# A change to a kernel

A Trainium2 kernel in Tile for eight cores. Each change is traced through the code before it is run; then its result is given, and at the end why.

## The inputs

From the reference program:

~~~python
D_MODEL = 2048
BATCH = 1
SEQ = 256
DEPTH = 1
N_META = 16
N_HEADS = 16
HEAD_DIM = 128
D_ATTN = N_HEADS * HEAD_DIM
KV_RANK = 256
IDX_HEADS = 8
IDX_DIM = 64
TOPK_MAX = 256
POOL_WINDOWS = (2, 4, 8, 16)
N_POOL_GROUPS = 4
D_POOL = D_MODEL // 2
POOL_GROUP = D_POOL // N_POOL_GROUPS
D_FF = 4 * D_MODEL
Q_BLOCK = 128
EPS = 1e-6
SPLIT_SIZES = (D_ATTN, KV_RANK, IDX_HEADS * IDX_DIM, IDX_DIM, IDX_HEADS, D_POOL, D_MODEL, D_MODEL)
N_IN = sum(SPLIT_SIZES)
kernel_name = "hybrid_dsa_multiscale_pool_gated"
_drawn_inputs = setup_float32
def setup_float32(seed: int = 0) -> dict:
    key = jax.random.key(0)
    ks = jax.random.split(key, 17)
    f32 = jnp.float32
    def nrm(k, shape, fan_in):
        return jax.random.normal(k, shape, f32) * (fan_in ** -0.5)
    def gain(k, shape):
        return 1.0 + 0.02 * jax.random.normal(k, shape, f32)
    return {
        "x": jax.random.normal(ks[0], (BATCH, SEQ, D_MODEL), f32),
        "meta_tokens": jax.random.normal(ks[1], (N_META, D_MODEL), f32),
        "norm_mix_g": gain(ks[2], (DEPTH, D_MODEL)),
        "w_in": nrm(ks[3], (DEPTH, D_MODEL, N_IN), D_MODEL),
        "kv_norm_g": gain(ks[4], (DEPTH, KV_RANK)),
        "idx_k_norm_g": gain(ks[5], (DEPTH, IDX_DIM)),
        "w_uk": nrm(ks[6], (DEPTH, N_HEADS, KV_RANK, HEAD_DIM), KV_RANK),
        "w_uv": nrm(ks[7], (DEPTH, N_HEADS, KV_RANK, HEAD_DIM), KV_RANK),
        "w_attn_o": nrm(ks[8], (DEPTH, D_ATTN, D_MODEL), D_ATTN),
        "w_pool": nrm(ks[9], (DEPTH, N_POOL_GROUPS, POOL_GROUP, POOL_GROUP), POOL_GROUP),
        "pool_scale": gain(ks[10], (DEPTH, D_POOL)),
        "w_pool_o": nrm(ks[11], (DEPTH, D_POOL, D_MODEL), D_POOL),
        "w_out": nrm(ks[12], (DEPTH, D_MODEL, D_MODEL), D_MODEL),
        "norm_mlp_g": gain(ks[13], (DEPTH, D_MODEL)),
        "w_mlp_in": nrm(ks[14], (DEPTH, D_MODEL, D_FF), D_MODEL),
        "w_mlp_out": nrm(ks[15], (DEPTH, D_FF, D_MODEL), D_FF),
        "final_norm_g": gain(ks[16], (D_MODEL,)),
    }
def setup_float32(seed=0):
    import zlib
    import numpy as np
    out = dict(_drawn_inputs(seed))
    spreads = {}
    factors = {'norm_mix_g': 3.267,
     'kv_norm_g': 8.0,
     'idx_k_norm_g': 4.654,
     'pool_scale': 18.448,
     'norm_mlp_g': 10.769,
     'final_norm_g': 8.441}
    for name, (base, spread) in spreads.items():
        noise = np.random.default_rng([zlib.crc32(name.encode()), seed]).standard_normal(out[name].shape)
        drawn = base * np.exp(spread * noise) if base else spread * noise
        out[name] = __import__('jax').numpy.asarray(drawn.astype(out[name].dtype))
    for name, factor in factors.items():
        out[name] = (out[name] * factor).astype(out[name].dtype)
    return out
def setup_inputs():
    return {k: jnp.asarray(v).astype(jnp.bfloat16) for k, v in setup_float32(0).items()}
~~~

## The kernel

This version passes the check below.

~~~python
from contextlib import ExitStack
from concourse import mybir
import concourse.bass as bass
from concourse.alu_op_type import AluOpType as A
BF = mybir.dt.bfloat16
F32 = mybir.dt.float32
FR = mybir.dt.float32r
AF = mybir.ActivationFunctionType
AX = mybir.AxisListType
ET = mybir.EngineType
EPS = 1e-6
NT = 272
BIG = 3e38
KT = ((0, 128), (128, 128), (256, 16))
def input_shard_spec():
    m = ("core_a", "core_b", "hbm")
    return {
        "w_uk": (None, m, None, None),
        "w_uv": (None, m, None, None),
        "w_attn_o": (None, None, m),
        "w_pool_o": (None, None, m),
        "w_out": (None, None, m),
        "w_mlp_in": (None, None, m),
        "w_mlp_out": (None, m, None),
    }
def kernel(tc, ins, outs):
    nc = tc.nc
    V, S, G, T = nc.vector, nc.scalar, nc.gpsimd, nc.tensor
    groups = [list(range(8))]
    pid = nc.partition_id()
    order = {ET.PE, ET.Activation, ET.DVE, ET.Pool, ET.SP}
    with tc.sbuf_pool(name="sb", bufs=1) as sb, tc.psum_pool(name="ps", bufs=1) as ps, \
            tc.manual_schedule(engines=order):
        def tile(shape, dt, name, **kw):
            return sb.tile(list(shape), dt, name=name, **kw)
        W8 = dict(tag="w8", bufs=7)
        T4 = dict(tag="t4", bufs=13)
        F1 = dict(tag="f1", bufs=5)
        T9 = dict(tag="t9", bufs=2)
        F2 = dict(tag="f2", bufs=4)
        def acc(name):
            return ps.tile([128, 512], F32, name=name, tag="acc", bufs=6)
        def trp(name):
            return ps.tile([128, 1024], BF, name=name, tag="tr", bufs=2)
        def acb(name):
            return ps.tile([128, 1024], BF, name=name, tag="acc", bufs=6)
        def hold(d, *after):
            for a in after:
                tc.add_manual_dep(d.ins, a.ins.name, mybir.DependencyInfo(
                    mybir.DependencyClass.Sync, mybir.DependencyReason.SCHED_ONLY), reason="hold")
        wd = []
        def wdma(out, in_, free=False):
            i = nc.sync.dma_start(out=out, in_=in_)
            if len(wd) >= 4 and not free:
                tc.add_manual_dep(
                    i.ins, wd[-4].ins.name,
                    mybir.DependencyInfo(mybir.DependencyClass.Sync, mybir.DependencyReason.SCHED_ONLY),
                    reason="throttle")
            if not free:
                wd.append(i)
            return i
        xa = tile([128, 2048], BF, "xa", **T4)
        xb = tile([128, 2048], BF, "xb", **T4)
        xm = tile([16, 2048], BF, "xm", **T4)
        xm8 = tile([128, 256], BF, "xm8")
        gs = tile([16, 128], BF, "gs")
        gs2 = tile([27, 128], BF, "gs2")
        gf = tile([128, 256], BF, "gf")
        S.dma_start(out=xa[16:128, :], in_=ins["x"][0, 0:112, :])
        S.dma_start(out=xb[:], in_=ins["x"][0, 112:240, :])
        nc.sync.dma_start(out=xa[0:16, :], in_=ins["meta_tokens"][:, :])
        nc.sync.dma_start(out=gs[:], in_=ins["norm_mix_g"][0].rearrange("(k p) -> k p", p=128))
        nc.sync.dma_start(out=xm[:], in_=ins["x"][0, 240:256, :])
        win = ins["w_in"][0].rearrange("(k p) n -> p k n", p=128)
        def load_win(name, off, n):
            t = tile([128, 16, n], BF, name, **(W8 if n == 256 else T4))
            w = 4 if n == 256 else 8
            for k in range(0, 16, w):
                wdma(t[:, k:k + w, :], win[:, k:k + w, bass.ds(pid * n + off, n)])
            return t
        wsh = tile([128, 16, 128], BF, "wsh", **T4)
        for k in range(0, 16, 4):
            wdma(wsh[:, k:k + 4, :], win[:, k:k + 4, bass.ds(pid * 128 + 2048, 128)], True)
        nc.sync.dma_start(out=xm8[:], in_=ins["x"][0, 240:256, :].rearrange("t (c f) -> (t c) f", f=256))
        wq = tile([128, 16, 256], BF, "wq", **W8)
        wga = tile([128, 16, 256], BF, "wga", **W8)
        wgb = tile([128, 16, 256], BF, "wgb", **W8)
        wuk = tile([128, 2, 2, 128], BF, "wuk")
        wuv = tile([128, 2, 2, 128], BF, "wuv")
        def win_part(t, off, k, free=False, kw=4):
            return wdma(t[:, k:k + kw, :], win[:, k:k + kw, bass.ds(pid * 256 + off, 256)], free)
        for k in range(0, 8, 4):
            win_part(wq, 0, k, True)
        win_part(wq, 0, 8, True, 3)
        nc.sync.dma_start(out=gs2[0:16, :], in_=ins["norm_mlp_g"][0].rearrange("(k p) -> k p", p=128))
        nc.sync.dma_start(out=gs2[16:18, :], in_=ins["kv_norm_g"][0].rearrange("(k p) -> k p", p=128))
        nc.sync.dma_start(out=gs2[18:19, 0:64], in_=ins["idx_k_norm_g"][:, :])
        nc.sync.dma_start(out=gs2[18:19, 64:128], in_=ins["idx_k_norm_g"][:, :])
        nc.sync.dma_start(out=gs2[19:27, :], in_=ins["pool_scale"][0].rearrange("(k p) -> k p", p=128))
        junkw = tile([128, 512], BF, "junkw")
        V.memset(junkw[:], 0.0)
        def dum(n):
            p = acc("dum")
            for _ in range(n):
                T.matmul(p[:, 0:512], lhsT=junkw[:, 0:128], rhs=junkw[:], start=True, stop=True)
        dum(7)
        zer = tile([128, 128], F32, "zer")
        G.memset(zer[:], 0.0)
        idf = tile([128, 128], F32, "idf")
        G.affine_select(out=idf[:], in_=zer[:], pattern=[[-1, 128]], compare_op=A.not_equal,
                        fill=1.0, base=0, channel_multiplier=1)
        identf = idf[:]
        ident = tile([128, 128], BF, "ident")
        V.tensor_copy(out=ident[:], in_=identf)
        identr = tile([128, 128], FR, "identr")
        V.tensor_copy(out=identr[:], in_=identf)
        onesf = tile([128, 1], F32, "onesf")
        V.memset(onesf[:], 1.0)
        onesr = tile([128, 2], FR, "onesr")
        V.tensor_copy(out=onesr[:], in_=onesf[:].to_broadcast([128, 2]))
        onesb = tile([128, 1], BF, "onesb")
        V.memset(onesb[:], 1.0)
        epsc = tile([128, 1], F32, "epsc")
        V.memset(epsc[:], EPS)
        mhalf = tile([128, 1], F32, "mhalf")
        V.memset(mhalf[:], -0.5)
        ss = tile([128, 3], F32, "ss")
        V.memset(ss[:], 1.0)
        ccol = tile([128, 3], F32, "ccol")
        V.memset(ccol[:], 1.0)
        warm = tile([128, 1], F32, "warm")
        S.activation(out=warm[:], in_=onesf[:], func=AF.Tanh)
        D8 = tile([128, 16], F32, "D8")
        V.tensor_reduce(out=D8[:], in_=identf.rearrange("p (t c) -> p t c", c=8), axis=AX.X, op=A.add)
        D32 = tile([128, 32], F32, "D32")
        V.tensor_reduce(out=D32[:], in_=identf.rearrange("p (e q) -> p q e", q=32), axis=AX.X, op=A.add)
        D16 = tile([128, 16], F32, "D16")
        V.tensor_reduce(out=D16[:], in_=identf.rearrange("p (e q) -> p q e", q=16), axis=AX.X, op=A.add)
        C0 = tile([32, 384], F32, "C0")
        C1 = tile([32, 384], F32, "C1")
        G.memset(C0[:], BIG)
        E0 = tile([72, 2, 128], F32, "E0")
        for par in range(2):
            G.affine_select(out=E0[64:72, par, :], in_=zer[64:72, 0:128], pattern=[[-2, 4], [0, 32]],
                            compare_op=A.not_equal, fill=1.0, base=-par, channel_multiplier=1)
        E = tile([72, 2, 128], FR, "E")
        G.tensor_copy(out=E[64:72], in_=E0[64:72])
        G.affine_select(out=C1[:], in_=C0[:], pattern=[[-1, 384]], compare_op=A.is_ge, fill=-BIG,
                        base=128 + 112, channel_multiplier=1)
        G.affine_select(out=C1[:], in_=C1[:], pattern=[[0, 384]], compare_op=A.is_ge, fill=-BIG,
                        base=-16, channel_multiplier=1)
        G.affine_select(out=C0[:], in_=C0[:], pattern=[[-1, 384]], compare_op=A.is_ge, fill=-BIG,
                        base=128, channel_multiplier=1)
        cT = tile([128, 2, 384], BF, "cT")
        V.memset(cT[:, :, NT:384], 0.0)
        pe = tile([128, 4, 384], BF, "pe")
        V.memset(pe[:, :, NT:384], 0.0)
        def pw(out, t):
            G.tensor_tensor(out=out, in0=t, in1=mhalf[0:t.shape[0], :].to_broadcast([t.shape[0], t.shape[1]]), op=A.pow)
        gp = trp("gp")
        T.transpose(gp[:, 0:16], gs[:], ident[0:16, 0:16])
        gmix = tile([128, 16], F32, "gmix")
        V.tensor_copy(out=gmix[:], in_=gp[:, 0:16])
        zT = tile([128, 2, 8, 128], BF, "zT", **T4)
        junk = zT[:].rearrange("p j f t -> p (j f t)")
        xT = tile([128, 16, NT], BF, "xT", **T9)
        sm8 = tile([128, 1], F32, "sm8")
        def xtr(xt, o, k0):
            p = acb(f"xt{o}{k0}")
            for k in range(4):
                T.transpose(p[:, k * 128:(k + 1) * 128], xt[:, (k0 + k) * 128:(k0 + k + 1) * 128], ident[:])
            return p
        def xev(p, o, k0, act):
            if act:
                for k in range(4):
                    S.activation(out=xT[:, k0 + k, o:o + 128], in_=p[:, k * 128:(k + 1) * 128], func=AF.Copy,
                                 scale=gmix[:, k0 + k:k0 + k + 1])
            else:
                V.tensor_tensor(out=xT[:, k0:k0 + 4, o:o + 128], in0=p[:, 0:512].rearrange("p (k t) -> p k t", k=4),
                                in1=gmix[:, k0:k0 + 4].unsqueeze(2).to_broadcast([128, 4, 128]), op=A.mult)
        ps_ = [xtr(xa, 0, k) for k in range(0, 16, 4)]
        xev(ps_[0], 0, 0, False)
        xev(ps_[1], 0, 4, False)
        xev(ps_[2], 0, 8, True)
        xev(ps_[3], 0, 12, True)
        p0 = xtr(xb, 128, 0)
        xev(p0, 128, 0, False)
        p = trp("xtm")
        for k in range(16):
            T.transpose(p[:, k * 16:k * 16 + 16], xm[:, k * 128:(k + 1) * 128], ident[0:16, 0:16])
        V.tensor_tensor(out=xT[:, :, 256:NT], in0=p[:, 0:256].rearrange("p (k t) -> p k t", k=16),
                        in1=gmix[:].unsqueeze(2).to_broadcast([128, 16, 16]), op=A.mult)
        ps_ = [xtr(xb, 128, k) for k in range(4, 16, 4)]
        xev(ps_[0], 128, 4, False)
        xev(ps_[1], 128, 8, False)
        xev(ps_[2], 128, 12, True)
        V.tensor_tensor(out=C1[:], in0=C1[:], in1=C0[:], op=A.max)
        qg = tile([128, 8, 32], FR, "qg")
        kcg = tile([128, 8, 34], FR, "kcg")
        kg = tile([64, 8, 34], FR, "kg")
        kgf = kg[:].rearrange("p r t -> p (r t)")
        cg = tile([128, 8, 2, 34], BF, "cg")
        first = ExitStack()
        cc = first.enter_context(tc.collective(replica_groups=groups, sems=3, shared_outs=[t[:] for t in (qg, kcg, kg, cg)]))
        TB4 = tile([128, 4, 144], F32, "TB4")
        for g in range(4):
            w = 2 << g
            G.memset(TB4[:, g], 1.0 / w)
            G.affine_select(out=TB4[:, g], in_=TB4[:, g], pattern=[[1, 144]], compare_op=A.is_ge, fill=0.0,
                            base=0, channel_multiplier=-1)
            G.affine_select(out=TB4[:, g], in_=TB4[:, g], pattern=[[-1, 144]], compare_op=A.is_ge, fill=0.0,
                            base=w - 1, channel_multiplier=1)
            G.affine_select(out=TB4[:, g], in_=TB4[:, g], pattern=[[1, 144]], compare_op=A.not_equal, fill=1.0 / w - 1.0,
                            base=0, channel_multiplier=-1)
        def row_of(dst, cols, parts, dlo=0):
            for i, (o, n) in enumerate(KT):
                T.matmul(dst[0:parts, o:o + n], lhsT=cols[0:n, i:i + 1].to_broadcast([n, parts]), rhs=identr[0:n, 0:n],
                         start=True, stop=True)
        GKV, GIDX, GPS = 16, 18, 19
        mk = tile([128, 2, NT], BF, "mk")
        yt = tile([128, 8, 32], BF, "yt")
        y2 = tile([128, 8, 8, 32], BF, "y2", **T4)
        og = [tile([128, 8, 256], BF, f"og{h}", **T4) for h in range(2)]
        mg = [tile([128, 8, 256], BF, f"mg{h}", **T4) for h in range(2)]
        hg = [tile([128, 8, 256], BF, f"hg{h}", **T4) for h in range(2)]
        h2 = tile([128, 2, 256], BF, "h2")
        hsq = tile([128, 2, 256], BF, "hsq")
        psq = None
        with first:
            sems = list(cc.sems)
            def send(s, out, in_, kind, pat, **kw):
                return cc.remote_dma_broadcast_einops(out, in_, remote_sem=s, **{kind: pat}, **kw)
            def gather(out, in_):
                s = sems.pop(0)
                cc.wait_inc(s, send(s, out, in_, "repeat", "R p f -> S p R f"), acquire=[out])
            def proj(w, m, name, lo=0):
                p = acc(name)
                for k in range(16):
                    T.matmul(p[:, 0:NT - lo], lhsT=w[:, k, m * 128:(m + 1) * 128], rhs=xT[:, k, lo:NT],
                             start=k == 0, stop=k == 15)
                return p
            p = proj(wsh, 0, "psh")
            S.activation(out=junk[:, 0:256], in_=xm8[:], func=AF.Square, accum_out=sm8[:])
            S.activation(out=junk, in_=xa[:], func=AF.Square, accum_out=ss[:, 0:1])
            S.activation(out=junk, in_=xb[:], func=AF.Square, accum_out=ss[:, 1:2])
            smp = acc("smp")
            T.matmul(smp[0:16, 0:1], lhsT=D8[:], rhs=sm8[:], start=True, stop=True)
            ksl = tile([128, NT], FR, "ksl")
            iksl = V.tensor_copy(out=ksl[:], in_=p[:, 0:NT])
            s_ = sems.pop(0)
            cc.wait_inc(s_, send(s_, kcg[:], ksl[:].rearrange("p (s t) -> p s t", s=8), "rearrange", "R p S t -> S p R t"),
                        acquire=[kcg[:]])
            s_ = sems.pop(0)
            inc = send(s_, qg[:].rearrange("p r (j t) -> p r j t", j=2), ksl[:, 16:NT].rearrange("p (j s t) -> p j s t", j=2, s=8),
                       "rearrange", "R p j S t -> S p R j t")
            csl = tile([128, 2, 34], BF, "csl")
            icsl = V.tensor_copy(out=csl[:], in_=kcg[:, 0:2, :])
            inc += send(s_, kg[:], kcg[0:64, 6, :], "repeat", "R p f -> S p R f")
            cc.wait_inc(s_, inc, acquire=[kg[:], qg[:]])
            gather(cg[:].rearrange("p r k t -> p r (k t)"), csl[:].rearrange("p k t -> p (k t)"))
            TB = tile([128, 144], FR, "TB")
            G.tensor_copy(out=TB[:], in_=TB4[:, pid // 2, :])
            xo = tile([128, 3, 256], BF, "xo")
            for i, (xt, n) in enumerate(((xa, 128), (xb, 128), (xm, 16))):
                G.tensor_copy(out=xo[0:n, i, :], in_=xt[:, bass.ds(pid * 256, 256)])
            hold(win_part(wq, 0, 11, True, 2), iksl)
            hold(win_part(wq, 0, 13, True, 3), icsl)
            wpin = load_win("wpin", 2888, 128)
            for h in range(2):
                wdma(wuk[:, :, h, :], ins["w_uk"][0, h].rearrange("(k p) e -> p k e", p=128), True)
                wdma(wuv[:, :, h, :], ins["w_uv"][0, h].rearrange("(k p) e -> p k e", p=128), True)
            for k in range(0, 16, 4):
                win_part(wga, 3912, k)
            wpool = tile([128, 4, 2, 256], BF, "wpool", **T4)
            for g in range(4):
                wdma(wpool[:, g], ins["w_pool"][0, g].rearrange("(k p) d -> p k d", p=128), True)
            for k in range(0, 16, 4):
                win_part(wgb, 5960, k)
            gT = tile([128, 32], F32, "gT")
            def part(p, w, m, k0, k1, lo=16):
                for k in range(k0, k1):
                    T.matmul(p[:, 0:NT - lo], lhsT=w[:, k, m * 128:(m + 1) * 128], rhs=xT[:, k, lo:NT],
                             start=k == 0, stop=k == 15)
            pq = [acc(f"pq{m}") for m in range(2)]
            part(pq[0], wq, 0, 0, 10)
            gp2 = trp("gp2")
            T.transpose(gp2[:, 0:27], gs2[:], ident[0:27, 0:27])
            V.tensor_copy(out=gT[:, 0:27], in_=gp2[:, 0:27])
            part(pq[1], wq, 1, 0, 10)
            ksq = tile([64, NT], FR, "ksq", **F1)
            kc = tile([128, 3], F32, "kc")
            V.memset(kc[:], 1.0)
            qs = tile([64, 2, 4, 32], FR, "qs")
            for par in range(2):
                h = slice(64 * par, 64 * par + 64)
                V.tensor_scalar(out=qs[:, par], in0=qg[h, 2:6, :], scalar1=gT[h, GIDX:GIDX + 1], scalar2=None, op0=A.mult)
            V.tensor_tensor(out=ksq[:], in0=kgf, in1=kgf, op=A.mult)
            V.tensor_copy(out=ss[0:16, 2:3], in_=smp[0:16, 0:1])
            ms = tile([128, 3], F32, "ms")
            V.tensor_scalar(out=ms[:], in0=ss[:], scalar1=1.0 / 2048, scalar2=EPS, op0=A.mult, op1=A.add)
            e2 = tile([128, 3], F32, "e2")
            V.tensor_scalar(out=e2[:], in0=ms[:], scalar1=EPS, scalar2=None, op0=A.mult)
            rs32 = tile([128, 3], F32, "rs32")
            pw(rs32[:], ms[:])
            rs = tile([128, 3], FR, "rs")
            G.tensor_copy(out=rs[:], in_=rs32[:])
            part(pq[0], wq, 0, 10, 12)
            wr = acc("wr")
            for par in range(2):
                T.matmul(wr[:, par * 32:par * 32 + 32], lhsT=E[64:72, par, :], rhs=qg[64:72, 6, :], start=True, stop=True)
            lgs, rls = [], []
            for par in range(2):
                lg = acc(f"lg{par}")
                T.matmul(lg[:, 0:NT], lhsT=qs[:, par].rearrange("p s q -> p (s q)"), rhs=kgf, start=True, stop=True)
                lgs.append(lg)
            kcp = acc("kcp")
            for i, (o, n) in enumerate(KT):
                T.matmul(kcp[0:n, 2 * i:2 * i + 2], lhsT=ksq[:, o:o + n], rhs=onesr[0:64, :], start=True, stop=True)
            part(pq[1], wq, 1, 10, 12)
            rls = [tile([128, NT], FR, f"rl{par}", **F1) for par in range(2)]
            S.activation(out=rls[0][:], in_=lgs[0][:, 0:NT], func=AF.Relu)
            ws = tile([128, 2, 32], FR, "ws")
            V.tensor_tensor(out=ws[:], in0=wr[:, 0:64].rearrange("p (a q) -> p a q", a=2),
                            in1=D32[:].unsqueeze(1).to_broadcast([128, 2, 32]), op=A.mult)
            V.tensor_scalar(out=rls[1][:], in0=lgs[1][:, 0:NT], scalar1=0.0, scalar2=None, op0=A.max)
            V.scalar_tensor_tensor(out=kc[:, 0:2], in0=kcp[:, 0:4:2], scalar=1.0 / 64, in1=e2[:, 0:2], op0=A.mult, op1=A.add)
            V.scalar_tensor_tensor(out=kc[0:16, 2:3], in0=kcp[0:16, 4:5], scalar=1.0 / 64, in1=e2[0:16, 2:3],
                                   op0=A.mult, op1=A.add)
            kcr = tile([128, 3], FR, "kcr")
            with nc.allow_low_precision("a factor of the ranking"):
                V.reciprocal(out=kcr[:], in_=kc[:])
            csq = tile([128, 2, NT], BF, "csq")
            S.activation(out=csq[:].rearrange("p k (r t) -> p k r t", r=8), in_=cg[:].rearrange("p r k t -> p k r t"), func=AF.Square)
            sc = acc("sc")
            for par in range(2):
                T.matmul(sc[0:32, 0:NT], lhsT=ws[:, par, :], rhs=rls[par][:], start=par == 0, stop=par == 1)
            part(pq[0], wq, 0, 12, 16)
            krp = acc("krp")
            row_of(krp, kcr, 32)
            part(pq[1], wq, 1, 12, 16)
            rbp = acc("rbp")
            row_of(rbp, rs, 128)
            sab = tile([32, NT], F32, "sab", **F1)
            S.activation(out=sab[:], in_=sc[0:32, 0:NT], func=AF.Abs)
        with tc.collective(replica_groups=groups, sems=3,
                           shared_outs=[t[:] for t in (mk, yt, y2)]) as cc:
            sems = list(cc.sems)
            s0 = tile([32, NT], F32, "s0")
            s1 = tile([32, NT], F32, "s1")
            m8 = tile([32, 8], F32, "m8")
            V.tensor_tensor(out=s0[:], in0=sc[0:32, 0:NT], in1=sab[:], op=A.mult)
            V.tensor_tensor(out=s0[:], in0=krp[0:32, 0:NT], in1=s0[:], op=A.mult)
            V.tensor_tensor(out=s0[:], in0=s0[:], in1=C1[:, bass.ds(112 - pid * 16, NT)], op=A.min)
            src = s0
            for r in range(9):
                V.max(out=m8[:], in_=src[:])
                if r == 8:
                    V.memset(m8[:, 4:8], BIG)
                imr = V.match_replace(out=s1[:], in_to_replace=m8[:], in_values=src[:], imm_value=-BIG)
                src = s1
            mb = tile([32, NT], BF, "mb")
            V.tensor_tensor(out=mb[:], in0=s1[:], in1=s0[:], op=A.is_ge)
            def new_mt():
                return sb.tile([128, 256], F32, name="mt", tag="mt", bufs=4)
            def evac(p):
                mt = new_mt()
                S.copy(out=mt[:], in_=p[:, 0:256])
                return mt
            qT = tile([128, 2, 256], BF, "qT")
            ccp = acc("ccp")
            for i, (o, n) in enumerate(KT):
                for k in range(2):
                    T.matmul(ccp[0:n, i:i + 1], lhsT=csq[:, k, o:o + n], rhs=onesb[:], start=k == 0, stop=k == 1)
            for i, (o, n) in enumerate(KT):
                S.activation(out=ccol[0:n, i:i + 1], in_=ccp[0:n, i:i + 1], func=AF.Identity, scale=1.0 / 256,
                             bias=e2[0:n, i:i + 1])
            xop = trp("xop")
            for m in range(2):
                for i, (o, n) in enumerate(KT):
                    T.transpose(xop[:, m * NT + o:m * NT + o + n], xo[0:n, i, m * 128:(m + 1) * 128], ident[0:n, 0:n])
            ccr = tile([128, 3], FR, "ccr")
            pw(ccr[:], ccol[:])
            ct0 = tile([128, 2, NT], F32, "ct0", **F2)
            for k in range(2):
                S.activation(out=ct0[:, k, :].rearrange("p (r t) -> p r t", r=8), in_=cg[:, :, k, :], func=AF.Copy, scale=gT[:, GKV + k:GKV + k + 1])
            xoT = tile([128, 2, 256], BF, "xoT")
            S.copy(out=xoT[:], in_=xop[:, 0:2 * NT].rearrange("p (m t) -> p m t", m=2)[:, :, 16:NT])
            ppx = acc("ppx")
            for k in range(16):
                T.matmul(ppx[:, 0:16], lhsT=wpin[:, k, :], rhs=xT[:, k, 256:NT], start=k == 0, stop=k == 15)
            px = tile([128, 16], FR, "px")
            S.copy(out=px[:], in_=ppx[:, 0:16])
            pp = acc("pp")
            for kt, (o, n) in enumerate(KT):
                if kt == 1:
                    crp = acc("crp")
                    row_of(crp, ccr, 128)
                    crow = tile([128, NT], F32, "crow", **F1)
                    S.copy(out=crow[:], in_=crp[:, 0:NT])
                    for k in range(2):
                        G.tensor_tensor(out=cT[:, k, 0:NT], in0=ct0[:, k, :], in1=crow[:], op=A.mult)
                    rb = tile([128, NT], F32, "rb")
                    S.copy(out=rb[:], in_=rbp[:, 0:NT])
                    rbq = tile([128, 256], F32, "rbq")
                    S.activation(out=rbq[:], in_=rbp[:, 16:NT], func=AF.Copy, scale=128 ** -0.5)
                    mts = [evac(pq[m]) for m in range(2)]
                    for m in range(2):
                        G.tensor_tensor(out=qT[:, m, :], in0=mts[m][:], in1=rbq[:], op=A.mult)
                if kt == 2:
                    T.matmul(pp[0:n, 256:384], lhsT=px[:], rhs=identr[:], start=True, stop=True)
                    continue
                for k in range(16):
                    T.matmul(pp[0:n, kt * 128:(kt + 1) * 128], lhsT=xT[:, k, o:o + n], rhs=wpin[:, k, :],
                             start=k == 0, stop=k == 15)
            nbig = tile([128, 128], BF, "nbig")
            G.tensor_scalar(out=nbig[:], in0=identf, scalar1=-1e30, scalar2=None, op0=A.mult)
            gmlp = tile([128, 2], F32, "gmlp")
            G.tensor_copy(out=gmlp[:], in_=gT[:, bass.ds(pid * 2, 2)])
            gmh = tile([128, 2], F32, "gmh")
            G.tensor_scalar(out=gmh[:], in0=gmlp[:], scalar1=0.5, scalar2=None, op0=A.mult)
            pt = tile([128, 3, 128], FR, "pt")
            for kt, (o, n) in enumerate(KT):
                S.activation(out=pt[0:n, kt, :], in_=pp[0:n, kt * 128:(kt + 1) * 128], func=AF.Copy, scale=rs32[0:n, kt:kt + 1])
            pga = [acc("pg") for _ in range(2)]
            for m in range(2):
                part(pga[m], wga, m, 0, 4)
            kT = tile([128, 2, NT], BF, "kT")
            for h in range(2):
                p = acc(f"pk{h}")
                for k in range(2):
                    T.matmul(p[:, 0:NT], lhsT=wuk[:, k, h, :], rhs=cT[:, k, 0:NT], start=k == 0, stop=k == 1)
                S.copy(out=kT[:, h, :], in_=p[:, 0:NT])
            vv = tile([128, 3, 256], BF, "vv")
            for kt in range(3):
                p = acc(f"pv{kt}")
                for k in range(2):
                    T.matmul(p[:, 0:256], lhsT=cT[:, k, kt * 128:kt * 128 + 128], rhs=wuv[:, k].rearrange("p h e -> p (h e)"),
                             start=k == 0, stop=k == 1)
                S.copy(out=vv[:, kt, :], in_=p[:, 0:256])
            ywp = acc("ywp")
            T.matmul(ywp[:, 0:128], lhsT=pt[:, 0, :], rhs=TB[:, 16:144], start=True, stop=False, skip_group_check=True)
            T.matmul(ywp[:, 112:256], lhsT=pt[:, 1, :], rhs=TB[:], start=False, stop=False, skip_group_check=True)
            T.matmul(ywp[:, 240:256], lhsT=pt[0:16, 2, :], rhs=TB[0:16, 0:16], start=False, stop=True, skip_group_check=True)
            yl = tile([128, 256], BF, "yl")
            S.copy(out=yl[:], in_=ywp[:, 0:256])
            s_ = sems.pop(0)
            cc.wait_inc(s_, send(s_, yt[:], yl[:].rearrange("p (s t) -> p s t", s=8), "rearrange", "R p S t -> S p R t"),
                        acquire=[yt[:]])
            ga = tile([128, 2, 256], F32, "ga", **F2)
            gb = tile([128, 2, 256], F32, "gb", **F2)
            def gate2(mt):
                G.tensor_tensor(out=mt[:], in0=mt[:], in1=rb[:, 16:NT], op=A.mult)
            def gate3(t, m, mt):
                S.activation(out=t[:, m, :], in_=mt[:], func=AF.Tanh, scale=0.5)
            py = acc("py")
            for k in range(4, 16, 4):
                for m in range(2):
                    part(pga[m], wga, m, k, k + 4)
            mts = [evac(p) for p in pga]
            pg0 = acc("pg")
            part(pg0, wgb, 0, 0, 8)
            for g in range(4):
                for d in range(2):
                    for h in range(2):
                        T.matmul(py[:, (2 * g + d) * 32:(2 * g + d) * 32 + 32], lhsT=wpool[:, g, h, d * 128:(d + 1) * 128],
                                 rhs=yt[:, 2 * g + h, :], start=h == 0, stop=h == 1)
            s_ = sems.pop(0)
            cc.wait_inc(s_, send(s_, mk[:], mb[:], "repeat", "R (j t) f -> S (R t) j f", sizes={"j": 2}), acquire=[mk[:]])
            y2l = tile([128, 8, 32], BF, "y2l")
            iy = V.tensor_tensor(out=y2l[:], in0=py[:, 0:256].rearrange("p (c t) -> p c t", c=8),
                            in1=gT[:, GPS:GPS + 8].unsqueeze(2).to_broadcast([128, 8, 32]), op=A.mult)
            gather(y2[:].rearrange("p r c t -> p r (c t)"), y2l[:].rearrange("p c t -> p (c t)"))
        with tc.collective(replica_groups=groups, sems=8, shared_outs=[t[:] for t in (*og, *mg, *hg)]) as cc:
            sems = list(cc.sems)
            gate2(mts[0])
            gate2(mts[1])
            def load_w(name, kt, n):
                return tile([128, kt, n], BF, name, **(W8 if kt == 16 else T4))
            def wpart(t, key, k, c0=0, n=256, kw=4):
                wdma(t[:, k:k + kw, :], ins[key][0].rearrange("(k p) n -> p k n", p=128)[:, k:k + kw, c0:c0 + n])
            def whalf(t, key, k, c0=0, kw=4, after=()):
                i, r = divmod(k, 8)
                wdma(t[:, k:k + kw, :], ins[key][0].rearrange("(r i p) n -> p i r n", i=2, p=128)[:, i, r:r + kw, c0:c0 + 256])
                hold(wd[-1], *after)
            wpo, wao, wout = load_w("wpo", 8, 256), load_w("wao", 16, 256), load_w("wout", 16, 256)
            wpart(wpo, "w_pool_o", 0)
            wpart(wpo, "w_pool_o", 4, kw=2)
            wpart(wpo, "w_pool_o", 6, kw=2)
            hold(wd[-1], imr)
            whalf(wao, "w_attn_o", 0)
            whalf(wao, "w_attn_o", 4, kw=2)
            whalf(wao, "w_attn_o", 6, kw=2)
            whalf(wao, "w_attn_o", 8, after=(iy,))
            whalf(wao, "w_attn_o", 12)
            wmi = [load_w(f"wmi{c}", 16, 256) for c in range(4)]
            wmo = [None] * 4
            sp = {}
            for j in range(2):
                for h in range(2):
                    s = sp[j, h] = acc(f"s{h}{j}")
                    T.matmul(s[:, 0:NT], lhsT=qT[:, h, j * 128:(j + 1) * 128], rhs=kT[:, h, :], start=True, stop=False)
            mx = tile([128, 4], F32, "mx")
            sm = tile([128, 4], F32, "sm")
            dg = tile([128, 4, 128], BF, "dg")
            pts = [tile([128, 3, 128], BF, f"pts{c}") for c in range(4)]
            for j in range(2):
                for h in range(2):
                    T.matmul(sp[j, h][:, 0:NT], lhsT=nbig[:], rhs=mk[:, j, :], start=False, stop=True)
            def amax(c):
                V.tensor_reduce(out=mx[:, c:c + 1], in_=sp[c // 2, c % 2][:, 0:NT], axis=AX.X, op=A.max, negate=True)
            def aexp(c):
                S.activation(out=pe[:, c, 0:NT], in_=sp[c // 2, c % 2][:, 0:NT], func=AF.Exp, bias=mx[:, c:c + 1],
                             accum_out=sm[:, c:c + 1])
            def adiag(c):
                V.reciprocal(out=sm[:, c:c + 2], in_=sm[:, c:c + 2])
                for i in (c, c + 1):
                    V.tensor_scalar(out=dg[:, i, :], in0=ident[:], scalar1=sm[:, i:i + 1], scalar2=None, op0=A.mult)
            def atr(c):
                pT = acc(f"pT{c}") if c > 1 else ps.tile([128, 512], F32, name=f"pT{c}", tag="tr", bufs=2)
                for kt in range(3):
                    T.matmul(pT[:, kt * 128:kt * 128 + 128], lhsT=pe[:, c, kt * 128:kt * 128 + 128], rhs=dg[:, c, :],
                             start=True, stop=True)
                return pT
            def acopy(c, pT):
                (S.copy if c % 2 else V.tensor_copy)(out=pts[c][:], in_=pT[:, 0:384].rearrange("p (k t) -> p k t", k=3))
            def attend(j):
                o_ = acc(f"o{j}")
                for h in range(2):
                    for kt in range(3):
                        T.matmul(o_[:, h * 128:(h + 1) * 128], lhsT=vv[:, kt, h * 128:(h + 1) * 128],
                                 rhs=pts[2 * j + h][:, kt, :], start=kt == 0, stop=kt == 2)
                ol = tile([128, 256], BF, f"ol{j}")
                if j:
                    i = S.copy(out=ol[:], in_=o_[:, 0:256])
                else:
                    i = V.tensor_copy(out=ol[:], in_=o_[:, 0:256])
                gather(og[j][:], ol[:])
                return i
            for c in range(4):
                amax(c)
                aexp(c)
            part(pg0, wgb, 0, 8, 16)
            pg1 = acc("pg")
            part(pg1, wgb, 1, 0, 6)
            adiag(0)
            t0, t1 = atr(0), atr(1)
            adiag(2)
            part(pg1, wgb, 1, 6, 10)
            acopy(0, t0)
            acopy(1, t1)
            t2, t3 = atr(2), atr(3)
            acopy(2, t2)
            acopy(3, t3)
            mb0 = evac(pg0)
            part(pg1, wgb, 1, 10, 12)
            i0 = attend(0)
            i1 = attend(1)
            whalf(wout, "w_out", 0)
            whalf(wout, "w_out", 4, kw=2)
            whalf(wout, "w_out", 6, kw=2)
            whalf(wout, "w_out", 8, after=(i1,))
            whalf(wout, "w_out", 12)
            part(pg1, wgb, 1, 12, 16)
            gate3(ga, 0, mts[0])
            gate3(ga, 1, mts[1])
            mb1 = evac(pg1)
            gate2(mb0)
            gate2(mb1)
            gate3(gb, 0, mb0)
            gate3(gb, 1, mb1)
            bb = tile([128, 2, 256], F32, "bb", **F2)
            pb = acc("pb")
            for m in range(2):
                for k in range(8):
                    T.matmul(pb[:, m * 256:(m + 1) * 256], lhsT=wpo[:, k, m * 128:(m + 1) * 128], rhs=y2[:, :, k, :],
                             start=k == 0, stop=k == 7)
            V.scalar_tensor_tensor(out=bb[:], in0=gb[:], scalar=1.0,
                                   in1=pb[:].rearrange("p (m t) -> p m t", m=2), op0=A.add, op1=A.mult)
            Sel = tile([128, 8, 16, 8], BF, "Sel")
            G.memset(Sel[:], 0.0)
            for c in range(8):
                G.tensor_copy(out=Sel[:, c, :, c], in_=D16[:])
            Perm = tile([128, 16, 8], BF, "Perm")
            G.tensor_copy(out=Perm[:], in_=ident[:].rearrange("p (c t) -> p t c", c=8))
            BM = tile([128, 16, 8], F32, "BM")
            G.tensor_scalar(out=BM[:], in0=D8[:].unsqueeze(2).to_broadcast([128, 16, 8]), scalar1=1.0 / 2048,
                            scalar2=None, op0=A.mult)
            def pieces(j, mk_, dst, src, apart):
                il, inc = [], 0
                for m in range(2):
                    il.append(mk_(m))
                    d = dst[j][:, :, m * 128:(m + 1) * 128]
                    if apart:
                        gather(d, src[:, m, :])
                    elif j == 0:
                        inc += send(sems[0], d, src[:, m, :], "repeat", "R p f -> S p R f")
                if not apart:
                    if j:
                        inc = send(sems[0], dst[j][:], src[:].rearrange("p m t -> p (m t)"), "repeat", "R p f -> S p R f")
                    cc.wait_inc(sems.pop(0), inc, acquire=[dst[j][:]])
                return il
            def attn_o(j):
                ml = tile([128, 2, 128], BF, f"ml{j}")
                def one(m):
                    pa = acc("pa")
                    for i in range(2):
                        for R in range(8):
                            T.matmul(pa[:, 0:128], lhsT=wao[:, 8 * i + R, m * 128:(m + 1) * 128],
                                     rhs=og[j][:, R, i * 128:(i + 1) * 128], start=i == 0 and R == 0, stop=i == 1 and R == 7)
                    t = sb.tile([128, 128], F32, name="mta", bufs=2)
                    V.scalar_tensor_tensor(out=t[:], in0=ga[:, m, j * 128:(j + 1) * 128], scalar=1.0, in1=pa[:, 0:128],
                                           op0=A.add, op1=A.mult)
                    return V.tensor_tensor(out=ml[:, m, :], in0=t[:], in1=bb[:, m, j * 128:(j + 1) * 128], op=A.add)
                return pieces(j, one, mg, ml, True)
            i = attn_o(0)
            whalf(wmi[0], "w_mlp_in", 0, kw=2, after=(i[0],))
            whalf(wmi[0], "w_mlp_in", 2, kw=2, after=(i[1],))
            i = attn_o(1)
            whalf(wmi[0], "w_mlp_in", 4, kw=2, after=(i[0],))
            xog = tile([128, 2, 256], F32, "xog", **F2)
            for m in range(2):
                S.activation(out=xog[:, m, :], in_=xoT[:, m, :], func=AF.Copy, scale=gmlp[:, m:m + 1])
            def w_out(j):
                ts = slice(j * 128, (j + 1) * 128)
                hl = tile([128, 2, 128], BF, f"hl{j}")
                phs = []
                def one(m):
                    ph = acc("ph")
                    phs.append(ph)
                    for i in range(2):
                        for R in range(8):
                            T.matmul(ph[:, 0:128], lhsT=wout[:, 8 * i + R, m * 128:(m + 1) * 128],
                                     rhs=mg[j][:, R, i * 128:(i + 1) * 128], start=i == 0 and R == 0, stop=i == 1 and R == 7)
                    return V.scalar_tensor_tensor(out=hl[:, m, :], in0=ph[:, 0:128], scalar=gmh[:, m:m + 1],
                                                  in1=xog[:, m, ts], op0=A.mult, op1=A.add)
                i = pieces(j, one, hg, hl, False)
                if j == 0:
                    whalf(wmi[0], "w_mlp_in", 6, kw=2, after=(i[0],))
                    whalf(wmi[0], "w_mlp_in", 8, after=(i[1],))
                    whalf(wmi[0], "w_mlp_in", 12)
                else:
                    whalf(wmi[1], "w_mlp_in", 0, 256, after=(i[1],))
                    whalf(wmi[1], "w_mlp_in", 4, 256)
                    whalf(wmi[1], "w_mlp_in", 8, 256)
                    whalf(wmi[1], "w_mlp_in", 12, 256)
                for m in range(2):
                    V.scalar_tensor_tensor(out=h2[:, m, ts], in0=phs[m][:, 0:128], scalar=0.5, in1=xoT[:, m, ts], op0=A.mult, op1=A.add)
                S.activation(out=hsq[:, :, ts], in_=h2[:, :, ts], func=AF.Square)
            psq = acc("psq")
            rtl = []
            def by_token(j):
                ts = slice(j * 128, (j + 1) * 128)
                for m in range(2):
                    T.matmul(psq[:, j:j + 1], lhsT=hsq[:, m, ts], rhs=onesb[:], start=m == 0, stop=m == 1)
                rp = trp(f"rp{j}")
                for m in range(2):
                    T.transpose(rp[:, m * 128:(m + 1) * 128], h2[:, m, ts], ident[:])
                rt = tile([128, 256], BF, f"rt{j}")
                S.copy(out=rt[:], in_=rp[:, 0:256])
                rtl.append(rt)
            w_out(0)
            w_out(1)
            by_token(0)
            for c in range(2, 4):
                for k in range(0, 16, 4):
                    whalf(wmi[c], "w_mlp_in", k, c * 256)
            for c in range(4):
                wmo[c] = tile([128, 8, 512], BF, f"wmo{c}", **(T9 if c < 2 else W8))
                for k in range(0, 8, 2):
                    wpart(wmo[c], "w_mlp_out", k, c * 512, 512, 2)
            gsrc = ins["final_norm_g"][:]
            nc.sync.dma_start(out=gf[:], in_=bass.AP(gsrc.tensor, gsrc.offset, [[0, 16], [256, 8], [1, 256]]))
        ssg = tile([128, 8, 2], F32, "ssg")
        rg = [tile([128, 256], BF, f"rg{j}") for j in range(2)]
        rv = [tile([128, 4, 512], BF, f"rv{j}", **T4) for j in range(2)]
        fo = [tile([128, 8, 256], BF, f"fo{j}", **T4) for j in range(2)]
        with tc.collective(replica_groups=groups, sems=8,
                           shared_outs=[t[:] for t in (ssg, *rg, *rv, *fo)]) as cc:
            sems = list(cc.sems)
            def mlp_in(c, j):
                pz = [acc("pz") for f in range(2)]
                for k in range(0, 16, 4):
                    for f in range(2):
                        for q in range(k, k + 4):
                            i, R = divmod(q, 8)
                            T.matmul(pz[f][:, 0:128], lhsT=wmi[c][:, q, f * 128:(f + 1) * 128],
                                     rhs=hg[j][:, R, i * 128:(i + 1) * 128], start=q == 0, stop=q == 15)
                zr = sb.tile([128, 256], F32, name="zr", bufs=2)
                for f in range(2):
                    S.activation(out=zr[:, f * 128:(f + 1) * 128], in_=pz[f][:, 0:128], func=AF.Relu)
                V.tensor_tensor(out=zT[:, j, 2 * c:2 * c + 2, :].rearrange("p f t -> p (f t)"), in0=zr[:], in1=zr[:], op=A.mult)
            mlp_in(0, 0)
            by_token(1)
            ssl = tile([128, 2], F32, "ssl")
            V.tensor_copy(out=ssl[:], in_=psq[:, 0:2])
            s_ = sems.pop(0)
            inc = send(s_, ssg[:], ssl[:], "repeat", "R p f -> S p R f")
            inc += send(s_, rg[0][:], rtl[0][:], "rearrange", "R (S t) f -> S (t R) f")
            inc += send(s_, rg[1][:], rtl[1][:], "rearrange", "R (S t) f -> S (R t) f")
            cc.wait_inc(s_, inc, acquire=[ssg[:], rg[0][:], rg[1][:]])
            mlp_in(0, 1)
            for c in range(1, 4):
                for j in range(2):
                    mlp_in(c, j)
                if c == 2:
                    S.activation(out=warm[:], in_=onesf[:], func=AF.Sqrt)
            s2 = tile([128, 2], F32, "s2")
            V.tensor_reduce(out=s2[:], in_=ssg[:].rearrange("p r j -> p j r"), axis=AX.X, op=A.add)
            V.tensor_scalar(out=s2[:], in0=s2[:], scalar1=1.0 / 2048, scalar2=EPS, op0=A.mult, op1=A.add)
            V.reciprocal(out=s2[:], in_=s2[:])
            fin = [tile([128, 256], F32, "fin0"), ps.tile([128, 256], F32, name="fin1", tag="tr", bufs=2)]
            yb = [tile([128, 4, 512], BF, f"yb{j}", **T4) for j in range(2)]
            def mm(p, j, n, i):
                for k in range(8):
                    T.matmul(p[:, 0:256], lhsT=zT[:, j, k, :], rhs=wmo[n][:, k, i * 256:(i + 1) * 256],
                             start=k == 0, stop=k == 7)
            def ev(p, j, n, i, dve=None):
                o = yb[j][:, n, i * 256:(i + 1) * 256]
                if (i if dve is None else dve):
                    return V.tensor_scalar(out=o, in0=p[:, 0:256], scalar1=s2[:, j:j + 1], scalar2=None, op0=A.mult)
                else:
                    return S.activation(out=o, in_=p[:, 0:256], func=AF.Copy, scale=s2[:, j:j + 1])
            def mlp_out(j, n):
                for i in range(2):
                    p = acc("pm")
                    mm(p, j, n, i)
                    ev(p, j, n, i)
            rsum = tile([128, 256], F32, "rsum", **T4)
            rvc = rv[0][:].rearrange("p n (h f) -> p (n h) f", h=2)
            def tree():
                V.tensor_reduce(out=rsum[:], in_=rvc[:, 0:4].rearrange("p r f -> p f r"), axis=AX.X, op=A.add)
            def tree2():
                pr = acc("pr")
                T.matmul(pr[:, 0:256], lhsT=ident[:], rhs=rg[0][:], start=True, stop=False)
                for r in range(4, 8):
                    T.matmul(pr[:, 0:256], lhsT=ident[:], rhs=rvc[:, r], start=False, stop=r == 7)
                V.tensor_tensor(out=fin[0][:], in0=rsum[:], in1=pr[:, 0:256], op=A.add)
            def reduce(j, n):
                if n == 0:
                    T.matmul(fin[j][:, 0:256], lhsT=Perm[:].rearrange("p t c -> p (t c)"), rhs=rg[j][:], start=True, stop=False,
                             skip_group_check=True)
                for c in (2 * n, 2 * n + 1):
                    T.matmul(fin[j][:, 0:256], lhsT=Sel[:, c].rearrange("p t c -> p (t c)"),
                             rhs=rv[j][:, n, (c % 2) * 256:(c % 2) * 256 + 256], start=False, stop=c == 7,
                             skip_group_check=True)
            def a2a(s, j, n, k):
                return send(s, rv[j][:, n:n + k, :], yb[j][:, n:n + k, :], "rearrange", "R (S t) n f -> S (R t) n f")
            def a2aw(j, n):
                s = sems.pop(0)
                cc.wait_inc(s, a2a(s, j, n, 2), acquire=[rv[j][:, n:n + 2, :]])
            fls, fqs, frs = {}, {}, {}
            def square(j):
                fl = tile([128, 256], BF, f"fl{j}")
                fq = tile([128, 1], F32, f"fq{j}")
                S.activation(out=fl[:], in_=fin[j][:], func=AF.Square, accum_out=fq[:])
                return fl, fq
            def final(j, fl, fq):
                fm = acc("fm")
                T.matmul(fm[:, 0:1], lhsT=BM[:].rearrange("p t c -> p (t c)"), rhs=fq[:], start=True, stop=True)
                fg = sb.tile([128, 256], F32, name="fg", tag="mt", bufs=4)
                V.tensor_tensor(out=fg[:], in0=fin[j][:], in1=gf[:], op=A.mult)
                fr = tile([128, 1], F32, f"fr{j}")
                S.activation(out=fr[:], in_=fm[:, 0:1], func=AF.Sqrt, bias=epsc[:])
                V.reciprocal(out=fr[:], in_=fr[:])
                V.tensor_scalar(out=fl[:], in0=fg[:], scalar1=fr[:], scalar2=None, op0=A.mult)
            ov = outs[0][0].rearrange("(j r t) (c f) -> j (t c) r f", j=2, r=8, f=256)
            s0_, s1_, sr, sf = (sems.pop(0) for _ in range(4))
            def one(n, i, dve=None):
                p = acc("pm")
                mm(p, 1, n, i)
                return ev(p, 1, n, i, dve)
            for n in range(4):
                if n == 3:
                    one(0, 0)
                mlp_out(0, n)
            cc.wait_inc(s0_, send(s0_, rvc, yb[0][:].rearrange("p n f -> p (n f)"), "rearrange", "R (S t) (c f) -> S (t c) R f", sizes={"c": 8}),
                        acquire=[rv[0][:]])
            one(0, 1)
            one(1, 0)
            tree()
            one(1, 1, 0)
            tree2()
            i1 = a2a(s1_, 1, 0, 2)
            fl0, fq0 = square(0)
            one(2, 0, 1)
            one(2, 1, 0)
            i1 += a2a(s1_, 1, 2, 1)
            final(0, fl0, fq0)
            cc.wait_inc(sf, send(sf, fo[0][:], fl0[:], "repeat", "R p f -> S p R f"), acquire=[fo[0][:]])
            cc.wait_inc(s1_, i1, acquire=[rv[1][:, 0:3, :]])
            inc = 0
            for i in range(2):
                p = acc("pm")
                mm(p, 1, 3, i)
                if i:
                    for n in range(3):
                        reduce(1, n)
                ev_ = ev(p, 1, 3, i)
                h = slice(i * 256, (i + 1) * 256)
                inc += send(sr, rv[1][:, 3, h], yb[1][:, 3, h], "rearrange", "R (S t) f -> S (R t) f")
            cc.wait_inc(sr, inc, acquire=[rv[1][:, 3:4, :]])
            od = nc.sync.dma_start(out=ov[0], in_=fo[0][:])
            hold(od, ev_)
            reduce(1, 3)
            fl, fq = square(1)
            final(1, fl, fq)
            for a, b in ((0, 48), (48, 96), (96, 128)):
                gather(fo[1][a:b], fl[a:b])
                (S if a == 48 else nc.sync).dma_start(out=ov[1][a:b], in_=fo[1][a:b])
~~~

## The check

Each version is built for the chip and then run in the instruction-level simulator with its race detector on. The run must end, and the outputs must be finite and agree with the reference within bounds. A version can fail by a data race, a semaphore race, a deadlock, NaN or inf, wrong values, a read of memory that it has not written, or a refusal by the build. The simulator fills memory that was never written with NaN and refuses most reads of bytes that still belong to an earlier tile. Tile gives a tile its slot at its first write; tiles of one tag take their slots in the order in which the code first writes them, while other ready work may be reordered; a deadlock over slots is found when the kernel is built. The race detector takes semaphore waits and drains, with what follows from them, as order. Queue order serves between TensorE's matmuls and transposes, except in the row-tile case below; on another engine it does not order a compute instruction's write after an earlier compute instruction's read, whatever the distance. It also counts as data races, when nothing orders them, two engines on one PSUM bank and 32-partition quadrant, reads included; two matmuls from different row tiles of one tiling mode into one bank and quadrant; and two Pool instructions in which different Q7 cores both read or both write the same 16 partitions, the cores being counted from each operand's start partition. A wait on an engine's compute instruction covers its earlier compute instructions. Most reads of SBUF or PSUM bytes last written under another tensor's name are refused, padding included.

## Change 1, to the kernel above

~~~diff
--- before.py
+++ after.py
@@ -760,8 +760,7 @@
                 fg = sb.tile([128, 256], F32, name="fg", tag="mt", bufs=4)
                 V.tensor_tensor(out=fg[:], in0=fin[j][:], in1=gf[:], op=A.mult)
                 fr = tile([128, 1], F32, f"fr{j}")
-                S.activation(out=fr[:], in_=fm[:, 0:1], func=AF.Sqrt, bias=epsc[:])
-                V.reciprocal(out=fr[:], in_=fr[:])
+                G.tensor_scalar(out=fr[:], in0=fm[:, 0:1], scalar1=EPS, scalar2=-0.5, op0=A.add, op1=A.pow)
                 V.tensor_scalar(out=fl[:], in0=fg[:], scalar1=fr[:], scalar2=None, op0=A.mult)
             ov = outs[0][0].rearrange("(j r t) (c f) -> j (t c) r f", j=2, r=8, f=256)
             s0_, s1_, sr, sf = (sems.pop(0) for _ in range(4))
~~~

### Trace

1. The diff has one hunk, inside `final(j, fl, fq)`. Two lines go: `S.activation(out=fr[:], in_=fm[:, 0:1], func=AF.Sqrt, bias=epsc[:])` and `V.reciprocal(out=fr[:], in_=fr[:])`. One line comes: `G.tensor_scalar(out=fr[:], in0=fm[:, 0:1], scalar1=EPS, scalar2=-0.5, op0=A.add, op1=A.pow)`. Touched are `fr` ([128, 1] F32, SBUF, one tile per `j`) and `fm` (PSUM, tag "acc", 6 slots). No semaphore, pool tag, shape or index changes.

2. Arithmetic. `T.matmul(fm[:, 0:1], lhsT=BM..., rhs=fq[:])` gives the mean square, since `BM` holds 1/2048 over the eight partitions of a token. Before: sqrt(mean + EPS), with `epsc` memset to EPS, then the reciprocal. After: (mean + EPS) to the power -0.5. These are the same function. The base is positive, because `fq` sums squares, so no NaN arises from the power. As numbers the two forms agree.

3. Is `pow` usable on this engine? `pw` issues `G.tensor_tensor(..., op=A.pow)` with `mhalf`, and `G.tensor_scalar` appears for `nbig`, `gmh` and `BM`. The opcode and the ALU operation both occur on the Pool queue. The immediates EPS and -0.5 are plain floats. The operation itself raises no finding.

4. Where do the operands lie? `fr = tile([128, 1], F32, f"fr{j}")` goes through `sb.tile`, so the output is SBUF. `fm = acc("fm")` goes through `ps.tile([128, 512], F32, name=name, tag="acc", bufs=6)`, with `ps` opened by `tc.psum_pool(name="ps", bufs=1)`. So `in0=fm[:, 0:1]` is a PSUM operand read by GpSimd.

5. May GpSimd read PSUM? The Trainium skill's page "PSUM — Partial Sum Buffer" states that GpSimd can neither read nor write PSUM, and that a GpSimd instruction with a PSUM operand fails the compiler back end's verifier. Does anything move the instruction elsewhere? `G` is `nc.gpsimd`, named explicitly, not `nc.any`, and `tc.manual_schedule(engines=order)` is in force; no printed line reroutes it. The operand is therefore illegal for its engine on both calls, `final(0, fl0, fq0)` and `final(1, fl, fq)`.

6. Do the other G lines of the kernel read PSUM, which would argue for tolerance? `pw(rs32[:], ms[:])` reads `ms`, SBUF. `pw(ccr[:], ccol[:])` reads `ccol`, which is filled first by `S.activation(out=ccol[0:n, i:i + 1], in_=ccp[...])`, an evacuation from PSUM. `gate2` multiplies `mt`, filled by `evac` through `S.copy`, with `rb`, itself copied by `S.copy(out=rb[:], in_=rbp[:, 0:NT])`. `G.tensor_tensor(out=cT[:, k, 0:NT], in0=ct0[:, k, :], in1=crow[:])` reads two SBUF tiles. `xo` reads `xa`, `xb`, `xm`; `TB` reads `TB4`; `gmlp` reads `gT`; all SBUF. Every other Pool operand in the file is in SBUF, so the new read is the only one of its kind.

7. Ordering around the new line. The matmul into `fm` is on TensorE, the new reader on Pool, and the consumer `V.tensor_scalar(out=fl[:], in0=fg[:], scalar1=fr[:], ...)` on VectorE. All three touch pool tiles, for which Tile makes the waits from the access history. The slot of `fm` would be released after its Pool reader instead of its ScalarE reader. No cycle arises: at j = 0 the next "acc" tile after `fm` is `pm` of the last `for i in range(2)` loop, the Pool read takes its data only from the matmul of `fm`, and the Pool sends written before it, behind which `tc.manual_schedule` keeps it, need nothing from it. On Pool the broadcast `send(sf, ...)` needs `fl`, which comes after `fr` in program order.

8. Leftovers. `epsc` keeps its memset and loses its reader; an unread tile holds no later access. `warm` still runs a Sqrt activation, which only affects tables. In-place `fr` is gone, so `fr` is written once and then read once. Nothing unwritten is read.

9. Weighing. Values, waits and slots close. The PSUM operand on GpSimd is certain on every schedule and is a static property of the instruction, met at build time before any simulated access. The forecast is a refusal by the build; the remaining doubt is only whether the operand check acts there or later.

Verdict before the run: the build refuses it (chance of passing: 3 in 100).

### Result

The version was refused by the build.

~~~text
AssertionError: tensor_scalar on nc.gpsimd: op0=add and op1=pow must each be one of bypass, add, subtract, mult, max, min, is_equal, is_gt, is_ge, is_le, is_lt, the Pool engine's TENSOR_SCALAR op set (neuron-cc: NCC_IXCG966 "Instruction engine check failed (Pool)"; a bit-vector op pair is a Vector-engine-only form there, NCC_IBIR766). not_equal and the bit-vector ops run on nc.vector.tensor_scalar; divide, pow, mod and abs_max on neither engine's tensor_scalar
~~~

## Trying a fix

The message refuses the new `G.tensor_scalar(...)` that fills `fr`: the Pool engine's tensor_scalar accepts a fixed list of operations, which has `add` but not `pow`, and it names VectorE's tensor_scalar as no home for `pow` either. Step 3 met `pow` on Pool only in `pw`, which is a tensor_tensor. The same line would also break a second rule, found in step 5: its input `fm[:, 0:1]` is in PSUM, which GpSimd cannot read. A repair can supply the addition of EPS by an engine that reads PSUM, with its result in SBUF, and then the power as a Pool tensor_tensor. `V.tensor_scalar` into `fr` does the first, `pw(fr[:], fr[:])` with `mhalf` does the second. The other Pool tensor_scalar lines, for `nbig`, `gmh` and `BM`, only multiply and read SBUF.

~~~diff
--- before.py
+++ after.py
@@ -761,5 +761,6 @@
                 V.tensor_tensor(out=fg[:], in0=fin[j][:], in1=gf[:], op=A.mult)
                 fr = tile([128, 1], F32, f"fr{j}")
-                G.tensor_scalar(out=fr[:], in0=fm[:, 0:1], scalar1=EPS, scalar2=-0.5, op0=A.add, op1=A.pow)
+                V.tensor_scalar(out=fr[:], in0=fm[:, 0:1], scalar1=EPS, scalar2=None, op0=A.add)
+                pw(fr[:], fr[:])
                 V.tensor_scalar(out=fl[:], in0=fg[:], scalar1=fr[:], scalar2=None, op0=A.mult)
             ov = outs[0][0].rearrange("(j r t) (c f) -> j (t c) r f", j=2, r=8, f=256)
~~~

The addition alone runs on VectorE, and the power has the form that `pw` already builds for `ccr` and `rs32`. Pool now reads only SBUF. No tile is added; `fr` is rewritten in place, as `gate2` does with `mt`. Tile orders matmul, addition, power and final multiply, and the Pool sends issued before the power need nothing from it. The small risk left is an in-place or one-column form that the build handles differently. Chance of passing: 93 in 100.

The patched version passed the check.

The run confirms that the patched version builds and agrees with the reference; it was not run on a chip. The patch cures the fault and keeps the power on Pool, but gives up the single fused Pool instruction: the addition of EPS now sits on VectorE. The in-place and one-column forms passed too. `epsc` and the `AF.Sqrt` warm-up stay without a use; no other line needs mending. No run tested the PSUM operand alone.

## Why change 1 failed

The rule is one of instruction sets: an ALU operation is legal on Pool only for the instruction whose set holds it. It comes from the message. Before the change these lines put no arithmetic on Pool: ScalarE took the square root, VectorE the reciprocal.

The PSUM operand is a second illegality, by the PSUM page of the Trainium skill. The message does not mention it, so that refusal was not seen.

On a chip. The build refuses this version, so no program exists and nothing reaches a chip.

The trace in hindsight. The forecast was right, but by a cause that the message does not name: step 5 decided it on the PSUM operand, and the build stopped at the op pair. Step 3 is false where it says "The operation itself raises no finding." It joined `pow` as seen in `G.tensor_tensor` to `G.tensor_scalar` calls that use only `mult`; that was a guess across instructions. Step 6 holds: the other Pool compute operands it lists are in SBUF. Step 5 stands by the skill page, though not run alone, and the patched version lacks that operand too, since VectorE reads `fm`. The doubt in step 9, whether the operand check acts at build or later, stays open.

To carry over. When arithmetic moves to `nc.gpsimd`, check each ALU op against the set of that very instruction, since `pow` in `tensor_tensor` does not license it in `tensor_scalar`, and check that no operand lies in PSUM.
